# A change to a kernel

A Trainium2 kernel in raw Bass for eight cores. Each change is traced through the code before it is run; then its result is given, and at the end why.

## The inputs

From the reference program:

~~~python
D_MODEL = 1024
BATCH = 1
SEQ = 1024
DEPTH = 1
CHUNK = 64
D_MIX = D_MODEL
D_CONV = D_MIX // 2
CONV_WIDTH = 3
N_HEADS = 8
HEAD_DIM = (D_MIX - D_CONV) // N_HEADS
D_ATTN = N_HEADS * HEAD_DIM
ROT_DIM = HEAD_DIM // 4
ROPE_THETA = 500000.0
IDX_HEADS = 4
IDX_DIM = 64
IDX_ROT_DIM = IDX_DIM // 4
INDEX_TOPK = 256
Q_BLOCK = 128
EPS = 1e-6
SPLIT_SIZES = (
    D_CONV, D_CONV, D_CONV, D_CONV,
    D_ATTN, D_ATTN, D_ATTN, D_ATTN,
    IDX_HEADS * IDX_DIM, IDX_DIM, IDX_HEADS,
)
PROJ_DIM = sum(SPLIT_SIZES)
kernel_name = "hybrid_shortconv_dsa_sandwich"
_drawn_inputs = setup_inputs
def setup_inputs(seed: int = 0) -> dict:
    key = jax.random.key(seed)
    ks = jax.random.split(key, 7)
    x = jax.random.normal(ks[0], (BATCH, SEQ, D_MODEL), jnp.float32)
    norm_pre_g = 1.0 + 0.05 * jax.random.normal(ks[1], (DEPTH, D_MODEL), jnp.float32)
    w_in = jax.random.normal(ks[2], (DEPTH, D_MODEL, PROJ_DIM), jnp.float32) * (D_MODEL ** -0.5)
    conv_w = jax.random.normal(ks[3], (DEPTH, CONV_WIDTH, D_CONV), jnp.float32) * (CONV_WIDTH ** -0.5)
    w_out = jax.random.normal(ks[4], (DEPTH, D_MIX, D_MODEL), jnp.float32) * (D_MIX ** -0.5)
    norm_post_g = 1.0 + 0.05 * jax.random.normal(ks[5], (DEPTH, D_MODEL), jnp.float32)
    return {"x": x, "norm_pre_g": norm_pre_g, "w_in": w_in, "conv_w": conv_w,
            "w_out": w_out, "norm_post_g": norm_post_g}
def setup_inputs(seed=0):
    import zlib
    import numpy as np
    out = dict(_drawn_inputs(seed))
    spreads = {}
    factors = {}
    for name, (base, spread) in spreads.items():
        noise = np.random.default_rng([zlib.crc32(name.encode()), seed]).standard_normal(out[name].shape)
        drawn = base * np.exp(spread * noise) if base else spread * noise
        out[name] = __import__('jax').numpy.asarray(drawn.astype(out[name].dtype))
    for name, factor in factors.items():
        out[name] = (out[name] * factor).astype(out[name].dtype)
    return out
~~~

## The kernel

This version passes the check below. Parts that the changes do not touch are left out, as marked.

~~~python
from contextlib import ExitStack
import numpy as np
import concourse.bass as bass
from concourse import mybir
F32 = mybir.dt.float32
F32R = mybir.dt.float32r
BF16 = mybir.dt.bfloat16
F16 = mybir.dt.float16
I32 = mybir.dt.int32
I16 = mybir.dt.int16
U16 = mybir.dt.uint16
ALU = mybir.AluOpType
ACT = mybir.ActivationFunctionType
CORES = 8
BLOCK_OF_CORE = (0, 3, 4, 7, 1, 2, 5, 6)
P = 128
SEQ, DM = 1024, 1024
TILES = SEQ // P
KB = DM // P
HALF = 512
CHUNK = 64
TOPK = 256
HEADS, HD = 8, 64
IH = 4
ROT = 16
RH = ROT // 2
DC = 512
CB = DC // P
TAPS = 3
HALO = TAPS - 1
OWN = P + HALO
IQC = IH * HD + IH
PAIRS = HEADS // 2
BIG = 3.0e38
ADMIT, REFUSE = 3.4028235e38, -3.3895314e38
EPS = 1e-6
SCALE = HD ** -0.5
IDX_SCALE = (HD ** -0.5) * (IH ** -0.5)
BITS = 16
RANK0 = 2.0 * TOPK
WARM_UP = 11
K_UNITS = (0, 1, 2, 6)
Q_BLOCK, H_BLOCK, C_BLOCK, ZA_BLOCK, ZC_BLOCK, B_BLOCK = range(6)
BLOCK_COL = {"q": 4 * DC, "h": 0, "c": 2 * DC, "zc": 3 * DC, "b": DC, "za": 7 * DC}
Q_UNITS = (3, 4, 5, 7)
V_UNITS = tuple(range(8, 12))
OWN_UNITS = {0: Q_UNITS, **{b: tuple(range(8 + 4 * b, 12 + 4 * b)) for b in range(1, 6)}}
OUT_UNITS = tuple(range(32, 40))
CONV_UNITS = OWN_UNITS[H_BLOCK] + OWN_UNITS[C_BLOCK]
RING = 5
PLACES = (0, 1, 2, 3, 4, 0, 1, 3, 2, 4, 0, 3)
FIRST_TAIL = CONV_UNITS[-1] + 1
CONV_PLACES = (1, 2, 4, 0)
TAIL_PLACES = (6, 3, 1, 2, 4, 0, 5)
FIRST = 2 * P
def steps(text):
    names = [(word.rstrip(".0123456789"), word) for word in text.split()]
    return [(name, *(int(n) for n in word[len(name):].split(".") if n)) for name, word in names]
SP_STEPS = steps("""w20 w14 w15 w16 w17 w18 w19 w21 w22 w23 w24 w25 w26 w27 w28 w29 w30 w31 w32 w33 w34 w35 w36 w37 xr w38 w39""")
PE_STEPS = steps("""W1.0 W1.1 W1.2 W1.3 W2.0 W2.1 W2.2 W2.3 S0 W3.0 S1 W3.1 S2 T0 W3.2 W3.3 S3 T1 O0 W4.0 S4 W4.1 O1 W4.2 T2 W4.3 S5
T3 W5.0 W5.1 T4 O2 W5.2 O3 W5.3 S6 T5 Y S7 O4 T6 F0 O5 F1 T7 F2 O6 F3 O7 F4 F5 F6 F7""")
ACT_STEPS = steps("""h21 h22 h23 h24 h25 h26 e0 e1 h27 t0 e2 ta h28 t1 g0 o0 h29 e3 g1 h30 o1
h31 t2 g2 h32 tc e4 t3 g3 h33 h34 e5 o2 t4 g4 h35 o3 h36 h37 t5 g5 e6 o4 h38 t6 g6 e7 o5 t7 g7 h39 o6 o7""")
DVE_STEPS = steps("""u m0 m1 m2 p0 ga r0 r1 m3 p1 o0 r2 r3 o1 m4 p2 gz m5 p3 r4 r5 o2 p4 o3 gb m6 p5 yq
r6 m7 o4 p6 o5 r7 p7 o6 o7""")
POOL_UNITS = tuple(range(20, 40))
CONV_AFTER = 27
TASKS = {3: ["P"], 5: ["R4", "R5"], 6: ["R6", "R7"], 7: ["Q"], 11: ["B"], 13: ["V0"], 14: ["V1"], 15: ["V2"], 17: ["V3"],
         20: ["V4"], 23: ["V5"], 27: ["H20"], 30: ["V6"], 31: ["V7"]}
V_BANK = (0, 1, 2, 3, 4, 5, 6, 7)
IDX_BANKS = (0, 1, 2)
CONV_BANK = {H_BLOCK: 0, C_BLOCK: 4}
LOGITS = [(h, n) for h in range(IH) for n in range(2)]
def build(nc, t_in, out):
    ctx = ExitStack()
    base = [(nc.sbuf_base + 63) // 64 * 64]
    size = {F32: 4, F32R: 4, BF16: 2, F16: 2, I32: 4}
    def place(name, shape, dt, at=None):
        n = (size[dt] * int(np.prod(shape[1:])) + 31) // 32 * 32
        off = base[0] if at is None else at
        if at is None:
            base[0] += n
        assert off + n <= nc.sbuf_usable_end, (name, off, n, nc.sbuf_usable_end)
        return nc.alloc_sbuf_tensor_at(name, shape, dt, offset=off), off, off + n
    def sem(name):
        return ctx.enter_context(nc.semaphore(name))
    with ctx:
        xh, X, _ = place("xh", [P, KB, SEQ], F32R)
        xl, o_xl, x_end = place("xl", [P, KB, SEQ], F32R)
        xraw, _, _ = place("xraw", [P, KB, SEQ], F32, o_xl)
        KH, o_KH, _ = place("KH", [P, PAIRS, SEQ], F32R)
        KL, o_KL, _ = place("KL", [P, PAIRS, SEQ], F32R)
        rotG, _, _ = place("rotG", [P, SEQ], F32, o_KH + (PAIRS - 1) * 4 * SEQ)
        rotX, _, _ = place("rotX", [P, SEQ], F32, o_KH + (PAIRS - 2) * 4 * SEQ)
        Kf, _, _ = place("Kf", [P, PAIRS, SEQ], F32, o_KL)
        rows = [place(f"rows{t}", [P, DM], F32, (o_KH if t < 4 else o_KL) + 4 * DM * (t % 4))[0] for t in range(TILES)]
        diag, _, _ = place("diag", [P, TILES, P], F32, o_KL)
        VP, o_V, _ = place("VP", [P, TILES, HEADS, 2, HD], F32R)
        wlo, o_wlo, _ = place("wlo", [P, RING, 2 * HALF], F32R)
        wraw, _, _ = place("wraw", [P, RING, 2 * HALF], F32, o_wlo)
        whi, o_whi, _ = place("whi", [P, RING, 2 * HALF], F32R)
        whi_raw, _, _ = place("whi_raw", [P, RING, 2 * HALF], F32, o_whi)
        ident, _, _ = place("ident", [P, P], F32)
        ones, _, _ = place("ones", [P, P], F32)
        rbc, o_rbc, _ = place("rbc", [P, SEQ], F32)
        bias, _, o_high = place("bias", [P, SEQ], BF16, o_rbc)
        mE, _, _ = place("mE", [P, SEQ], BF16, o_rbc)
        mC, _, _ = place("mC", [P, SEQ], F16, o_high)
        junk_low, _, _ = place("junk_low", [P, SEQ], BF16, o_high)
        xo, o_xo, _ = place("xo", [P, 2, KB, P], F32R)
        xoh, xol = xo[:, 0, :, :], xo[:, 1, :, :]
        xg, _, _ = place("xg", [P, KB, OWN], F32)
        rotC, o_rot, _ = place("rotC", [P, SEQ], F32)
        rotS, _, _ = place("rotS", [P, SEQ], F32)
        QTh, _, _ = place("QTh", [P, PAIRS, P], F32R)
        QTl, _, _ = place("QTl", [P, PAIRS, P], F32R)
        key, o_key, _ = place("key", [P, SEQ], F32)
        kd, o_kd, _ = place("kd", [P, SEQ], F32)
        junk_high, _, _ = place("junk_high", [P, SEQ], BF16, o_kd)
        x_first, _, _ = place("x_first", [P, SEQ], F32, o_kd)
        kt, _, _ = place("kt", [P, SEQ], I32, o_kd)
        adm2, _, _ = place("adm2", [P, SEQ], F32, o_kd)
        more = ((o_key, o_kd), (o_rot, o_rot + 4 * SEQ))
        more_raw = [place(f"more_raw{a}", [P, 2 * HALF], F32, o)[0] for a, (o, _) in enumerate(more)]
        more_lo = [place(f"more_lo{a}", [P, 2 * HALF], F32R, o)[0] for a, (o, _) in enumerate(more)]
        more_hi = [place(f"more_hi{a}", [P, 2 * HALF], F32R, o)[0] for a, (_, o) in enumerate(more)]
        def small(name, n):
            return place(name, [P, n], F32)[0]
        gp = small("gp", KB)
        taps, _, _ = place("taps", [P, CB, TAPS], F32)
        r2_diag, r2b = small("r2_diag", OWN), small("r2b", OWN)
        cosq, sinq = small("cosq", RH), small("sinq", RH)
        stdT, rstd = small("stdT", TILES), small("rstd", TILES)
        ssT = small("ssT", TILES)
        own = rstd[:, TILES - 1:TILES]
        half_rstd, half_rstd2, halo_rstd2 = small("half_rstd", 1), small("half_rstd2", 1), small("halo_rstd2", 1)
        eps, zero = small("eps", 1), small("zero", 1)
        wI = small("wI", IH)
        cnt, below, ge, cm, cand = (small(n, 1) for n in ("cnt", "below", "ge", "cm", "cand"))
        need = small("need", 1)
        nmax, rsum, rinv = small("nmax", HEADS), small("rsum", HEADS), small("rinv", HEADS)
        sso, stdo, rstdo = small("sso", 4), small("stdo", 1), small("rstdo", 1)
        r1, r2 = small("r1", HEADS * RH), small("r2", HEADS * RH)
        wi2, _, e = place("wi2", [P, KB, P], F32R, o_V)
        kiraw, _, e = place("kiraw", [P, KB, HD], F32, e)
        iqh, o_iqh, e = place("iqh", [P, KB, IQC], F32R, e)
        iql, o_iql, e = place("iql", [P, KB, IQC], F32R, e)
        iqraw, _, _ = place("iqraw", [P, KB, IQC], F32, o_iql)
        kk, o_kk, e = place("kk", [P, SEQ], F32, e)
        assert e <= o_V + (TILES - 1) * 2 * 4 * DC
        ks, _, _ = place("ks", [P, SEQ], F32, o_KL + (PAIRS - 1) * 4 * SEQ)
        kc, _, _ = place("kc", [P, SEQ], F32, o_kd)
        kiH, _, e = place("kiH", [P, SEQ], F32R, o_V)
        rl, _, e = place("rl", [P, 2, HALF], F32, e)
        adm, _, e = place("adm", [P, SEQ], F32, e)
        qiH, _, e = place("qiH", [P, IH, P], F32R, e)
        qiL, _, e = place("qiL", [P, IH, P], F32R, e)
        iq, _, e = place("iq", [P, (IH + 1) * HD], F32, e)
        last_v = o_V + (TILES - 1) * 2 * 4 * DC
        assert e <= o_kk
        qs, _, _ = place("qs", [P, DC], F32, last_v)
        Pr, o_Pr, e = place("Pr", [P, 2, SEQ], F32, X)
        PT, o_PT, e = place("PT", [P, 2, TILES, 2, P], F32R, e)
        hT, _, e = place("hT", [P, CB, OWN], F32, e)
        u, _, e = place("u", [P, CB, OWN], F32, e)
        cv, _, e = place("cv", [P, CB, P], F32, e)
        cv1, _, e = place("cv1", [P, CB, P], F32, e)
        cv2, _, e = place("cv2", [P, CB, P], F32, e)
        tz, _, e = place("tz", [P, DC], F32, e)
        gz, _, e = place("gz", [P, DC], F32, e)
        ga, _, e = place("ga", [P, DC], F32, e)
        yf, _, e = place("yf", [P, PAIRS, P], F32, e)
        other, _, e = place("other", [P, 2, P], F32, e)
        yTh, _, e = place("yTh", [P, KB, P], F32R, e)
        yTl, _, e = place("yTl", [P, KB, P], F32R, e)
        assert e <= x_end
        oS, _, e = place("oS", [P, DM], F32, o_Pr)
        sqo, _, e = place("sqo", [P, DM], F32, e)
        xr, _, _ = place("xr", [P, DM], F32, o_xo)
        gP, _, _ = place("gP", [P, DM], F32, o_xo + 4 * DM)
        banks = ctx.enter_context(nc.psum_tensor("banks", [P, 8, HALF], F32))
        pb = [banks[:, b, :] for b in range(8)]
        names = """gp_loaded ki_tables_loaded rope_loaded tables_loaded xg_loaded xo_loaded adm_loaded adm2_loaded taps_loaded xr_loaded gP_loaded
            ki_swapped stored consts_ready ident_ready x_hi x_lo wi_hi wi_lo iqw_hi iqw_lo
            w_hi w_lo v_w_hi xg_ready row_squares first_hi first_lo std_ready rstd_ready
            diag_ready rbc_psum rbc_ready ki_psum ki_tmp ki_sum ki_rope ki_hi ki_lo iq_psum iq_ready iq_rope qiT_psum qi_hi qi_lo
            logit_psum relu_ready key_step cand_ready below_ready search_step kd_ready sel_step bias_ready
            k_half k_psum k_raw k_gathered k_rope k_hi k_lo own_unit own_psum q_ready q_rope qT_psum qT_hi qT_lo v_psum v_unit v_hi v_lo
            r2_built r2_psum r2_ready h_ready u_ready conv_step tz_ready gated y_conv s_psum s_masked p_ready t_psum
            t_hi t_lo p_inv ga_scaled o_psum o_other o_step o_summed y_attn gzT_psum yc_hi yc_lo ya_hi ya_lo out_unit out_psum out_sq out_step out_std out_scaled out_ready""".split()
        S = {n: sem(n) for n in names}
        row_loaded = [sem(f"row_loaded{t}") for t in range(TILES)]
        first_loaded = sem("first_loaded")
        x_loaded = [sem(f"x_loaded{k}") for k in range(KB)]
        x_first_loaded = [sem(f"x_first_loaded{n}") for n in range(2)]
        ki_w_loaded = [sem(f"ki_w_loaded{a}") for a in range(2)]
        iq_w_loaded = [sem(f"iq_w_loaded{a}") for a in range(2)]
        unit_loaded = [sem(f"unit_loaded{a}") for a in range(len(TAIL_PLACES))]
        second_loaded = [sem(f"second_loaded{a}") for a in range(RING)]
        k_back = [sem(f"k_back{a}") for a in range(PAIRS)]
        def v_parts(t):
            split = VP[:, t, :, :, :].rearrange("p (g r) s d -> p g (r s) d", r=2)
            return split[:, :, 0:4:3, :], split[:, :, 1:3, :]
        def v_psum(t):
            return pb[V_BANK[t]].rearrange("p (g s d) -> p g s d", s=2, d=HD)
        def junk_of(step):
            return junk_high if step < BITS else junk_low
        block = ctx.enter_context(nc.Block())
        def released(n):
            if n in K_UNITS:
                half, second = divmod(K_UNITS.index(n), 2)
                return (S["k_psum"], 4 * half + 4) if second else (S["k_half"], half + 1)
            if n in V_UNITS:
                return (S["v_unit"], n - V_UNITS[0] + 1) if n < V_UNITS[-1] else (S["v_psum"], TILES)
            if n in OUT_UNITS:
                return S["out_unit"], n - OUT_UNITS[0] + 1
            b, j = next((b, us.index(n)) for b, us in OWN_UNITS.items() if n in us)
            return (S["own_unit"], 3 * b + j + 1) if j < 3 else (S["own_psum"], b + 1)
        def place_of(n):
            if n in CONV_UNITS:
                return CONV_PLACES[CONV_UNITS.index(n) // 2]
            return PLACES[n] if n < len(PLACES) else TAIL_PLACES[(n - FIRST_TAIL) % len(TAIL_PLACES)]
        def in_hi_half(n):
            return n in CONV_UNITS and CONV_UNITS.index(n) % 2 == 1
        def unit_raw(n):
            a = place_of(n)
            if in_hi_half(n):
                return whi_raw[:, a, :]
            return wraw[:, a, :] if a < RING else more_raw[a - RING][:]
        def unit_lo(n):
            a = place_of(n)
            return wlo[:, a, :] if a < RING else more_lo[a - RING][:]
        def unit_hi(n):
            a = place_of(n)
            return whi[:, a, :] if a < RING else more_hi[a - RING][:]
        def unit_is_hi(n):
            if n in V_UNITS:
                return S["v_w_hi"], n - V_UNITS[0] + 1
            return S["w_hi"], sum(1 for m in range(n + 1) if m not in CONV_UNITS + V_UNITS)
        def unit_is_split(n):
            return S["w_lo"], sum(1 for m in range(n + 1) if m not in CONV_UNITS)
        def unit_arrived(n):
            if in_hi_half(n):
                return second_loaded[place_of(n)], 16
            return unit_loaded[place_of(n)], 16 * sum(1 for m in range(n + 1) if place_of(m) == place_of(n) and not in_hi_half(m))
        @block.sync
        def _(sp):
            def load_unit(n):
                if place_of(n) >= RING and n < FIRST_TAIL + len(TAIL_PLACES):
                    sp.wait_ge(*((S["bias_ready"], 1) if place_of(n) == RING else (S["k_rope"], 3)))
                elif n >= RING:
                    before = CONV_UNITS[0] if n in CONV_UNITS else n
                    sp.wait_ge(*released(max(m for m in range(before) if place_of(m) == place_of(n))))
                sp.dma_start(unit_raw(n), t_in["units"][n]).then_inc(unit_arrived(n)[0], 16)
            def load_x(k):
                sp.dma_start(xraw[:, k, :], t_in["xT"][k]).then_inc(x_loaded[k], 16)
# ... lines 257 to 288 left out
                def gather_k(b):
                    sp.wait_ge(S["k_raw"], 2 * b + 2)
                    for r in range(2):
                        to, of = 2 * ROT * b + ROT * r, HD * r
                        sp.dma_start(rotG[to:to + ROT, :], Kf[of:of + ROT, b, :]).then_inc(S["k_gathered"], 16)
                        sp.dma_start(rotX[to:to + RH, :], Kf[of + RH:of + ROT, b, :]).then_inc(S["k_gathered"], 16)
                        sp.dma_start(rotX[to + RH:to + ROT, :], Kf[of:of + RH, b, :]).then_inc(S["k_gathered"], 16)
                def scatter_k(b):
                    sp.wait_ge(S["k_rope"], 3)
                    for r in range(2):
                        of, to = 2 * ROT * b + ROT * r, HD * r
                        sp.dma_start(Kf[to:to + ROT, b, :], rotG[of:of + ROT, :]).then_inc(k_back[b], 16)
# ... lines 301 to 333 left out
        def _(pool):
# ... lines 335 to 342 left out
            def split_unit(n):
                pool.wait_ge(*unit_is_hi(n))
                g.tensor_tensor(unit_lo(n), unit_raw(n), unit_hi(n).bitcast(F32), ALU.subtract).then_inc(S["w_lo"], 1)
# ... lines 346 to 348 left out
            def rotate_k():
                pool.wait_ge(S["ki_tables_loaded"], 32)
                pool.wait_ge(S["tables_loaded"], 32)
                pool.wait_ge(S["k_gathered"], 16 * 6 * PAIRS)
                g.tensor_tensor(rotX[:], rotX[:], rotS[:], ALU.mult).then_inc(S["k_rope"], 1)
                g.tensor_tensor(rotG[:], rotG[:], rotC[:], ALU.mult).then_inc(S["k_rope"], 1)
                pool.wait_ge(S["k_rope"], 2)
                g.tensor_tensor(rotG[:], rotG[:], rotX[:], ALU.add).then_inc(S["k_rope"], 1)
            def split_k(b):
                if b == 0:
                    for back in k_back:
                        pool.wait_ge(back, 32)
                g.tensor_scalar(KH[:, b, :], Kf[:, b, :], 1.0, None, ALU.mult).then_inc(S["k_hi"], 1)
                pool.wait_ge(S["k_hi"], b + 1)
                g.tensor_tensor(KL[:, b, :], Kf[:, b, :], KH[:, b, :].bitcast(F32), ALU.subtract).then_inc(S["k_lo"], 1)
            split_unit(2)
            pool.wait_ge(S["ki_lo"], 2)
# ... lines 366 to 377 left out
            def convolve():
                done = S["conv_step"]
                pool.wait_ge(S["taps_loaded"], 16)
                pool.wait_ge(S["u_ready"], 1)
                for tap, to in ((2, cv), (1, cv1), (0, cv2)):
                    g.tensor_tensor(to[:], u[:, :, tap:tap + P], taps[:, :, tap:tap + 1].to_broadcast((P, CB, P)), ALU.mult).then_inc(done, 1)
                pool.wait_ge(done, 2)
                g.tensor_tensor(cv[:], cv[:], cv1[:], ALU.add).then_inc(done, 1)
                pool.wait_ge(done, 4)
                g.tensor_tensor(cv[:], cv[:], cv2[:], ALU.add).then_inc(done, 1)
# ... lines 388 to 392 left out
        def _(pe):
            mm = nc.tensor.matmul
            def three(acc, lh, ll, rh, rl_, first, last):
                mm(acc, lh, rh, start=first, stop=False)
                mm(acc, lh, rl_, start=False, stop=False)
                return mm(acc, ll, rh, start=False, stop=last)
            def k_job(cb, n, k, unit, kk_):
                wh = unit_hi(unit).rearrange("p (k c) -> p k c", k=4)[:, kk_, (cb % 2) * P:(cb % 2 + 1) * P]
                wl = unit_lo(unit).rearrange("p (k c) -> p k c", k=4)[:, kk_, (cb % 2) * P:(cb % 2 + 1) * P]
                cols = slice(n * HALF, (n + 1) * HALF)
                return three(pb[3 + 2 * (cb % 2) + n], wh, wl, xh[:, k, cols], xl[:, k, cols], k == 0, k == KB - 1)
            pe.wait_ge(S["ident_ready"], 2)
            for _ in range(WARM_UP):
                mm(pb[7][:, 0:P], ident[:], ident[:], start=True, stop=True)
            for k in range(KB):
                if k % 4 == 0:
                    pe.wait_ge(S["wi_lo"], k // 4 + 1)
                for n in range(2):
                    pe.wait_ge(S["x_lo"], 2 * k + n + 1 if k < 2 else k + 3)
                    cols = slice(n * HALF, (n + 1) * HALF)
                    mm(pb[n], wi2[:, k, :], xh[:, k, cols], start=(k == 0), stop=False)
                    i = mm(pb[n], wi2[:, k, :], xl[:, k, cols], start=False, stop=(k == KB - 1))
                    if k == KB - 1:
                        i.then_inc(S["ki_psum"], 1)
# ... lines 417 to 420 left out
                for cb in range(2):
                    for n in range(2):
                        i = k_job(cb, n, k, k // 4, k % 4)
                        if k == KB - 1:
                            i.then_inc(S["k_psum"], 1)
                        elif k == 3 and cb == n == 1:
                            i.then_inc(S["k_half"], 1)
            pe.wait_ge(S["consts_ready"], 1)
            pe.wait_ge(S["diag_ready"], 1)
            for n, b in enumerate((2, 7)):
                mm(pb[b], ones[:], diag[:, 4 * n:4 * n + 4, :].rearrange("p t s -> p (t s)"), start=True, stop=True).then_inc(S["rbc_psum"], 1)
            own_cols = slice(SEQ - P, SEQ)
            pe.wait_ge(S["rbc_ready"], 1)
            for k in range(KB):
                if k % 4 == 0:
                    pe.wait_ge(S["iqw_lo"], k // 4 + 1)
                acc = pb[2][:, 0:IQC]
                i = three(acc, xh[:, k, own_cols], xl[:, k, own_cols], iqh[:, k, :], iql[:, k, :], k == 0, k == KB - 1)
            i.then_inc(S["iq_psum"], 1)
            def own_unit(b, j, bank):
                n = OWN_UNITS[b][j]
                pe.wait_ge(*unit_is_split(n))
                hi, lo = unit_hi(n), unit_lo(n)
                for kk_ in range(2):
                    k = 2 * j + kk_
                    cols = slice(kk_ * HALF, (kk_ + 1) * HALF)
                    x_hi, x_lo = (xh[:, k, own_cols], xl[:, k, own_cols]) if b == Q_BLOCK else (xoh[:, k, :], xol[:, k, :])
                    i = three(pb[bank], x_hi, x_lo, hi[:, cols], lo[:, cols], k == 0, k == KB - 1)
                i.then_inc(S["own_unit"] if j < 3 else S["own_psum"], 1)
            def conv_unit(b, j):
                n = OWN_UNITS[b][j]
                pe.wait_ge(*unit_arrived(n))
                for k in (2 * j, 2 * j + 1):
                    for cb in range(CB):
                        cols = slice((k % 2) * HALF + cb * P, (k % 2) * HALF + (cb + 1) * P)
                        i = mm(pb[CONV_BANK[b] + cb][:, 0:OWN], unit_raw(n)[:, cols], xg[:, k, :], start=(k == 0), stop=(k == KB - 1))
                i.then_inc(S["own_unit"] if j < 3 else S["own_psum"], 1)
            def k_second(k):
                unit = K_UNITS[2 + k // 4]
                if k % 4 == 0:
                    pe.wait_ge(*unit_is_split(unit))
                for cb in (2, 3):
                    for n in range(2):
                        if k == 0:
                            pe.wait_ge(S["k_raw"], 2 * (cb - 2) + n + 1)
                        i = k_job(cb, n, k, unit, k % 4)
                        if k == KB - 1:
                            i.then_inc(S["k_psum"], 1)
                        elif k == 3 and cb == 3 and n == 1:
                            i.then_inc(S["k_half"], 1)
            def logits(j):
                h, n = LOGITS[j]
                if j >= 3:
                    pe.wait_ge(S["relu_ready"], j - 2)
                cols = slice(n * HALF, (n + 1) * HALF)
                mm(pb[IDX_BANKS[j % 3]], qiH[:, h, :], kiH[:, cols], start=True, stop=False)
                mm(pb[IDX_BANKS[j % 3]], qiL[0:HD, h, :], kiH[0:HD, cols], start=False, stop=True).then_inc(S["logit_psum"], 1)
            k_second(0)
            pe.wait_ge(S["iq_rope"], 6)
            for h in range(IH):
                i = nc.tensor.transpose(pb[2][:, h * P:(h + 1) * P], iq[:, h * HD:h * HD + P], ident[:])
            i.then_inc(S["qiT_psum"], 1)
            k_second(1)
            k_second(2)
            pe.wait_ge(S["ki_lo"], 2)
            pe.wait_ge(S["qi_hi"], 2)
            pe.wait_ge(S["qi_lo"], 1)
            for j in range(3):
                logits(j)
            k_second(3)
            pe.wait_ge(S["rbc_ready"], 2)
            own_unit(Q_BLOCK, 0, 7)
            for j in range(3, 6):
                logits(j)
            own_unit(Q_BLOCK, 1, 7)
            for j in range(6, len(LOGITS)):
                logits(j)
            own_unit(Q_BLOCK, 2, 7)
            for k in range(4, KB - 1):
                k_second(k)
            own_unit(Q_BLOCK, 3, 7)
            k_second(KB - 1)
            pe.wait_ge(S["q_rope"], 6)
            for b in range(PAIRS):
                i = nc.tensor.transpose(pb[7][:, b * P:(b + 1) * P], qs[:, b * P:(b + 1) * P], ident[:])
            i.then_inc(S["qT_psum"], 1)
            def v_step(t, k):
                b = V_BANK[t]
                if k == 0:
                    if b < 3:
                        pe.wait_ge(S["relu_ready"], len(LOGITS))
                    elif b < 7:
                        pe.wait_ge(S["k_raw"], b + 2)
                    else:
                        pe.wait_ge(S["r2_ready"], 1)
                tile_rows = slice(t * P, (t + 1) * P)
                n = V_UNITS[k // 2]
                if t == 0 and k % 2 == 0:
                    pe.wait_ge(*unit_is_split(n))
                cols = slice((k % 2) * HALF, (k % 2 + 1) * HALF)
                i = three(pb[b], xh[:, k, tile_rows], xl[:, k, tile_rows], unit_hi(n)[:, cols], unit_lo(n)[:, cols], k == 0, k == KB - 1)
                if k == KB - 1:
                    i.then_inc(S["v_psum"], 1)
                elif t == TILES - 1 and k % 2 == 1:
                    i.then_inc(S["v_unit"], 1)
            for n in range(4):
                for t in range(3):
                    for k in (2 * n, 2 * n + 1):
                        v_step(t, k)
            for t in range(3, TILES - 2):
                if t == 3:
                    pe.wait_ge(S["qT_lo"], 1)
                    pe.wait_ge(S["r2_built"], 2)
                    mm(pb[7][:, 0:OWN], ones[:], r2_diag[:], start=True, stop=True).then_inc(S["r2_psum"], 1)
                for k in range(KB):
                    v_step(t, k)
            for k in range(KB):
                for t in (TILES - 2, TILES - 1):
                    v_step(t, k)
            for kind, *at in PE_STEPS:
                a = at[0] if at else None
                if kind == "W":
                    j = at[1]
                    if a == H_BLOCK and j == 0:
                        pe.wait_ge(S["v_lo"], 4)
                        pe.wait_ge(S["xg_ready"], 1)
                    if a == C_BLOCK and j == 0:
                        pe.wait_ge(S["v_lo"], TILES)
                    if a == ZA_BLOCK and j == 0:
                        pe.wait_ge(S["u_ready"], 1)
                        pe.wait_ge(S["xo_loaded"], 32)
                    if a == ZC_BLOCK and j == 0:
                        pe.wait_ge(S["gated"], 1)
                    if a == B_BLOCK and j == 0:
                        pe.wait_ge(S["gated"], 2)
                    if a in CONV_BANK:
                        conv_unit(a, j)
                    else:
                        own_unit(a, j, 7)
                if kind == "S":
                    b0 = 5 * (a % 2)
                    blk, r = a // 2, HD * (a % 2)
                    if a == 0:
                        pe.wait_ge(S["qT_lo"], 1)
                    if a < 2:
                        pe.wait_ge(S["u_ready"] if a else S["h_ready"], 1)
                    pe.wait_ge(S["k_lo"], a // 2 + 1)
                    if a >= 2:
                        pe.wait_ge(S["s_masked"], a - 1)
                    for n in range(2):
                        cols = slice(n * HALF, (n + 1) * HALF)
                        i = three(pb[b0 + n], QTh[r:r + HD, blk, :], QTl[r:r + HD, blk, :], KH[r:r + HD, blk, cols], KL[r:r + HD, blk, cols], True, True)
                    i.then_inc(S["s_psum"], 1)
                if kind == "T":
                    pe.wait_ge(S["p_ready"], a + 1)
                    if a == 0:
                        pe.wait_ge(S["h_ready"], 1)
                    for hf in range(2):
                        if a >= 1:
                            pe.wait_ge(S["t_lo"], a)
                        for jj in range(4):
                            j = 4 * hf + jj
                            i = nc.tensor.transpose(pb[2 + hf][:, jj * P:(jj + 1) * P], Pr[:, a % 2, j * P:(j + 1) * P], ident[:])
                        i.then_inc(S["t_psum"], 1)
                if kind == "O":
                    pe.wait_ge(S["t_lo"], a + 1)
                    if a % 2:
                        pe.wait_ge(S["o_summed"], a)
                    elif a:
                        pe.wait_ge(S["ya_lo"], a // 2)
                    else:
                        pe.wait_ge(S["u_ready"], 1)
                        pe.wait_ge(S["v_lo"], TILES)
                    for j in range(TILES):
                        i = mm(pb[4][:, 0:2 * P], VP[:, j, a, :, :].rearrange("p s d -> p (s d)"),
                               PT[:, a % 2, j, :, :].rearrange("p s r -> p (s r)"), start=(j == 0), stop=(j == TILES - 1))
                    if a % 2:
                        pe.wait_ge(S["ga_scaled"], a + 1)
                        i = nc.tensor.transpose(pb[4][:, 2 * P:3 * P], ga[:, (a // 2) * P:(a // 2 + 1) * P], ident[:])
                    i.then_inc(S["o_psum"], 1)
                if kind == "Y":
                    pe.wait_ge(S["gated"], 3)
                    for b in range(CB):
                        i = nc.tensor.transpose(pb[7][:, b * P:(b + 1) * P], gz[:, b * P:(b + 1) * P], ident[:])
                    i.then_inc(S["gzT_psum"], 1)
                if kind == "F":
                    n = OUT_UNITS[a]
                    if a == 0:
                        pe.wait_ge(S["s_masked"], HEADS - 1)
                    pe.wait_ge(S["yc_lo"] if a < 4 else S["ya_lo"], 1 if a < 4 else a - 3)
                    pe.wait_ge(*unit_is_split(n))
                    for hf in range(2):
                        cols = slice(hf * HALF, (hf + 1) * HALF)
                        i = three(pb[hf], yTh[:, a, :], yTl[:, a, :], unit_hi(n)[:, cols], unit_lo(n)[:, cols], a == 0, a == KB - 1)
                        if a == KB - 1:
                            i.then_inc(S["out_psum"], 1)
                    if a < KB - 1:
                        i.then_inc(S["out_unit"], 1)
        @block.scalar
        def _(act):
            A = nc.scalar.activation
            def round_unit(n):
                act.wait_ge(*unit_arrived(n))
                A(unit_hi(n), unit_raw(n), ACT.Copy).then_inc(S["v_w_hi"] if n in V_UNITS else S["w_hi"], 1)
            nc.scalar.preload_act_table(ACT.Sqrt)
            act.wait_ge(S["gp_loaded"], 16)
            def round_ki(a):
                act.wait_ge(ki_w_loaded[a], 16)
                A(wi2[:, 4 * a:4 * a + 4, 0:HD], kiraw[:, 4 * a:4 * a + 4, :], ACT.Copy).then_inc(S["wi_hi"], 1)
            for k in range(KB):
                if k == 0:
                    for n in range(2):
                        cols = slice(n * HALF, (n + 1) * HALF)
                        act.wait_ge(x_first_loaded[n], 16)
                        A(xh[:, 0, cols], x_first[:, cols], ACT.Copy, scale=gp[:, 0:1]).then_inc(S["x_hi"], 1)
                        if n == 0:
                            round_ki(0)
                    act.wait_ge(first_loaded, 16)
                    A(whi[:, 0, 0:FIRST], wraw[:, 0, 0:FIRST], ACT.Copy).then_inc(S["first_hi"], 1)
                if k == 1:
                    act.wait_ge(x_loaded[1], 16)
                    for n in range(2):
                        cols = slice(n * HALF, (n + 1) * HALF)
                        A(xh[:, 1, cols], xraw[:, 1, cols], ACT.Copy, scale=gp[:, 1:2]).then_inc(S["x_hi"], 1)
                    act.wait_ge(*unit_arrived(0))
                    A(whi[:, 0, FIRST:], wraw[:, 0, FIRST:], ACT.Copy).then_inc(S["w_hi"], 1)
                if k >= 2:
                    act.wait_ge(x_loaded[k], 16)
                    A(xh[:, k, :], xraw[:, k, :], ACT.Copy, scale=gp[:, k:k + 1]).then_inc(S["x_hi"], 1)
                if k == 3:
                    round_ki(1)
                    round_unit(1)
            for t in range(TILES):
                act.wait_ge(row_loaded[t], 16)
                A(rows[t][:], rows[t][:], ACT.Square, accum_out=ssT[:, t:t + 1]).then_inc(S["row_squares"], 1)
            act.wait_ge(S["consts_ready"], 1)
            act.wait_ge(S["row_squares"], TILES)
            A(stdT[:], ssT[:], ACT.Sqrt, bias=eps[:], scale=1.0 / DM).then_inc(S["std_ready"], 1)
            nc.scalar.preload_act_table(ACT.Exp)
            for a in range(2):
                act.wait_ge(iq_w_loaded[a], 16)
                A(iqh[:, 4 * a:4 * a + 4, :], iqraw[:, 4 * a:4 * a + 4, :], ACT.Copy).then_inc(S["iqw_hi"], 1)
            round_unit(2)
            for n, b in enumerate((2, 7)):
                act.wait_ge(S["rbc_psum"], n + 1)
                A(rbc[:, n * HALF:(n + 1) * HALF], pb[b], ACT.Copy).then_inc(S["rbc_ready"], 1)
            for n in range(2):
                act.wait_ge(S["ki_psum"], n + 1)
                A(ks[0:HD, n * HALF:(n + 1) * HALF], pb[n][HD:P, :], ACT.Copy).then_inc(S["ki_tmp"], 1)
            for n in (3, 4, 5):
                round_unit(n)
            act.wait_ge(S["iq_psum"], 1)
            act.wait_ge(S["rstd_ready"], 1)
            A(iq[:, 0:IH * HD], pb[2][:, 0:IH * HD], ACT.Copy, scale=own)
            A(wI[:], pb[2][:, IH * HD:IQC], ACT.Copy, scale=own).then_inc(S["iq_ready"], 1)
            round_unit(6)
            act.wait_ge(S["qiT_psum"], 1)
            A(qiH[0:HD, :, :].rearrange("p h s -> p (h s)"), pb[2][0:HD, :], ACT.Copy).then_inc(S["qi_hi"], 1)
            act.wait_ge(S["qi_hi"], 1)
            A(qiH[HD:P, :, :], qiH[0:HD, :, :].bitcast(F32), ACT.Copy).then_inc(S["qi_hi"], 1)
            act.wait_ge(S["ki_rope"], 3)
            for n in range(2):
                cols = slice(n * HALF, (n + 1) * HALF)
                A(kiH[0:HD, cols], kk[0:HD, cols], ACT.Copy).then_inc(S["ki_hi"], 1)
            for j, (h, n) in enumerate(LOGITS):
                act.wait_ge(S["logit_psum"], j + 1)
                if j >= 2:
                    act.wait_ge(S["key_step"], j - 1)
                A(rl[:, j % 2, :], pb[IDX_BANKS[j % 3]], ACT.Relu, scale=IDX_SCALE).then_inc(S["relu_ready"], 1)
            for n in (7, 8, 9):
                round_unit(n)
            def task(s):
                if s[0] == "H":
                    round_unit(int(s[1:]))
                if s == "P":
                    act.wait_ge(S["own_psum"], 1)
                    A(qs[:], pb[7], ACT.Copy, scale=own).then_inc(S["q_ready"], 1)
                if s == "B":
                    act.wait_ge(S["r2_psum"], 1)
                    A(r2b[:], pb[7][:, 0:OWN], ACT.Copy).then_inc(S["r2_ready"], 1)
                if s[0] == "Q":
                    act.wait_ge(S["qT_psum"], 1)
                    A(QTh[:].rearrange("p b s -> p (b s)"), pb[7], ACT.Copy).then_inc(S["qT_hi"], 1)
                if s[0] == "V":
                    t = int(s[1:])
                    act.wait_ge(S["v_psum"], t + 1)
                    A(v_parts(t)[0], v_psum(t), ACT.Copy, scale=rstd[:, t:t + 1]).then_inc(S["v_hi"], 1)
            def count(step, src):
                act.wait_ge(S["cand_ready"], step + 1 + (step >= BITS))
                A(junk_of(step)[:, HALF:SEQ], src, ACT.Sign, scale=-1.0, bias=cand[:], accum_out=below[:]).then_inc(S["below_ready"], 1)
            act.wait_ge(S["key_step"], 12)
            for step in range(2 * BITS + 1):
                for s in TASKS.get(step, ()):
# ... lines 714 to 720 left out
                if step == 2 * BITS - 1:
# ... lines 722 to 724 left out
                    A(junk_low[:], key[:], ACT.Sign, scale=-1.0, bias=cand[:], accum_out=below[:]).then_inc(S["below_ready"], 1)
            for kind, *at in ACT_STEPS:
                a = at[0] if at else None
                if kind == "v":
                    task(f"V{a}")
                if kind == "h":
                    round_unit(a)
                if kind == "ta":
                    act.wait_ge(S["own_psum"], ZA_BLOCK + 1)
                    A(tz[:], pb[7], ACT.Tanh, scale=half_rstd[:]).then_inc(S["tz_ready"], 1)
# ... lines 735 to 738 left out
                if kind == "e":
                    act.wait_ge(S["s_masked"], a + 1)
                    A(Pr[:, a % 2, :], Pr[:, a % 2, :], ACT.Exp, bias=nmax[:, a:a + 1], scale=-1.0, accum_out=rsum[:, a:a + 1]).then_inc(S["p_ready"], 1)
                if kind == "t":
# ... lines 743 to 752 left out
                if kind == "g":
                    mine = slice(a * HD, (a + 1) * HD)
                    act.wait_ge(S["gated"], 1)
                    act.wait_ge(S["p_inv"], 2 * a + 2)
                    A(ga[:, mine], ga[:, mine], ACT.Copy, scale=rinv[:, a:a + 1]).then_inc(S["ga_scaled"], 1)
            nc.scalar.preload_act_table(ACT.Sqrt)
            act.wait_ge(S["t_lo"], HEADS)
# ... lines 760 to 768 left out
        def _(dve):
            V = nc.vector
            def rotate(src, heads, st):
# ... lines 772 to 774 left out
                x1, x2 = v[:, :, 0:RH], v[:, :, RH:ROT]
                a, b = (r[:, 0:heads * RH].rearrange("p (h d) -> p h d", d=RH) for r in (r1, r2))
                V.tensor_tensor(a, x2, s, ALU.mult).then_inc(st, 1)
                V.tensor_tensor(b, x1, s, ALU.mult).then_inc(st, 1)
# ... lines 779 to 785 left out
            def rest_of_ki(a):
                dve.wait_ge(S["wi_hi"], a + 1)
                V.tensor_tensor(wi2[:, 4 * a:4 * a + 4, HD:P], kiraw[:, 4 * a:4 * a + 4, :], wi2[:, 4 * a:4 * a + 4, 0:HD].bitcast(F32), ALU.subtract).then_inc(S["wi_lo"], 1)
            def rest_of_x(k, raw, cols):
                return V.scalar_tensor_tensor(xl[:, k, cols], raw, gp[:, k:k + 1], xh[:, k, cols].bitcast(F32), ALU.mult, ALU.subtract)
# ... lines 791 to 823 left out
            def scale_k(j):
                b, n = divmod(j, 2)
                cols = slice(n * HALF, (n + 1) * HALF)
                dve.wait_ge(S["k_psum"], j + 1)
                dve.wait_ge(S["rbc_ready"], n + 1)
                V.tensor_tensor(Kf[:, b, cols], pb[3 + 2 * (b % 2) + n], rbc[:, cols], ALU.mult).then_inc(S["k_raw"], 1)
            def scale_h():
                dve.wait_ge(S["own_psum"], H_BLOCK + 1)
                dve.wait_ge(S["r2_ready"], 1)
                V.tensor_tensor(hT[:], banks[:, 0:CB, 0:OWN], r2b[:].unsqueeze(1).to_broadcast((P, CB, OWN)), ALU.mult).then_inc(S["h_ready"], 1)
            def rest_of_v(t):
                hi, lo = v_parts(t)
                dve.wait_ge(S["v_hi"], t + 1)
                for s in range(2):
                    i = V.scalar_tensor_tensor(lo[:, :, s, :], v_psum(t)[:, :, s, :], rstd[:, t:t + 1], hi[:, :, s, :].bitcast(F32), ALU.mult, ALU.subtract)
                i.then_inc(S["v_lo"], 1)
# ... lines 840 to 859 left out
            KEY_STEP = S["key_step"]
# ... lines 861 to 878 left out
            def task(s):
                if s[0] == "R":
                    scale_k(int(s[1:]))
                if s[0] == "V":
                    rest_of_v(int(s[1:]))
                if s == "P":
                    dve.wait_ge(S["q_ready"], 1)
                    dve.wait_ge(S["iq_rope"], 6)
                    rotate(qs[:], HEADS, S["q_rope"])
                if s[0] == "Q":
                    dve.wait_ge(S["qT_hi"], 1)
                    V.tensor_tensor(QTl[:].rearrange("p b s -> p (b s)"), pb[7], QTh[:].bitcast(F32).rearrange("p b s -> p (b s)"), ALU.subtract).then_inc(S["qT_lo"], 1)
            SM = S["search_step"]
            sm = 0
            V.memset(cand[:], -0.5).then_inc(S["cand_ready"], 1)
            for step in range(2 * BITS + 1):
# ... lines 895 to 919 left out
                V.tensor_scalar(cand[:], ge[:], width, cm[:], ALU.mult, ALU.add).then_inc(S["cand_ready"], 1)
            last = S["cand_ready"], 2 * BITS + 2
            at = 3 * 2 * BITS
            st = S["sel_step"]
            dve.wait_ge(*last)
            V.tensor_scalar(mE[:], key[:], cand[:], None, ALU.is_equal).then_inc(st, 1)
            dve.wait_ge(st, at + 1)
# ... lines 927 to 937 left out
            V.scalar_tensor_tensor(bias[:], mE[:], -BIG, adm2[:], ALU.mult, ALU.min).then_inc(S["bias_ready"], 1)
            for kind, *at in DVE_STEPS:
                a = at[0] if at else None
                if kind == "v":
                    rest_of_v(a)
                if kind == "u":
                    dve.wait_ge(S["own_psum"], C_BLOCK + 1)
                    dve.wait_ge(S["h_ready"], 1)
                    V.tensor_tensor(u[:], banks[:, CB:2 * CB, 0:OWN], hT[:], ALU.mult).then_inc(S["u_ready"], 1)
                if kind == "ga":
                    dve.wait_ge(S["tz_ready"], 1)
                    V.scalar_tensor_tensor(ga[:], tz[:], 1.0, pb[7], ALU.add, ALU.mult).then_inc(S["gated"], 1)
                if kind == "gz":
                    dve.wait_ge(S["tz_ready"], 2)
                    V.scalar_tensor_tensor(gz[:], tz[:], 1.0, pb[7], ALU.add, ALU.mult).then_inc(S["gated"], 1)
                if kind == "gb":
                    dve.wait_ge(S["own_psum"], B_BLOCK + 1)
                    dve.wait_ge(S["gated"], 2)
                    V.scalar_tensor_tensor(gz[:], pb[7], half_rstd2[:], gz[:], ALU.mult, ALU.mult).then_inc(S["gated"], 1)
                if kind == "m":
                    b0 = 5 * (a % 2)
                    dve.wait_ge(S["s_psum"], a + 1)
                    if a == 0:
                        dve.wait_ge(S["bias_ready"], 1)
                    if a >= 2:
                        dve.wait_ge(S["t_psum"], 2 * (a - 1))
                    V.tensor_tensor_reduce(Pr[:, a % 2, :], banks[:, b0:b0 + 2, :].rearrange("p b s -> p (b s)"), bias[:],
                                           -SCALE, BIG, ALU.add, ALU.min, nmax[:, a:a + 1]).then_inc(S["s_masked"], 1)
                if kind == "r":
                    dve.wait_ge(S["p_ready"], a + 1)
# ... lines 968 to 974 left out
                if kind == "o":
# ... lines 976 to 981 left out
                    if a % 2:
# ... lines 983 to 987 left out
                        V.tensor_tensor(yTl[:, 4 + pair, :], pb[4][:, 3 * P:4 * P], yTh[:, 4 + pair, :].bitcast(F32), ALU.subtract).then_inc(S["ya_lo"], 1)
                if kind == "yq":
                    dve.wait_ge(S["gzT_psum"], 1)
                    dve.wait_ge(S["conv_step"], 5)
# ... lines 992 to 1012 left out
def kernel(x, norm_pre_g, w_in, conv_w, w_out, norm_post_g):
# ... lines 1014 to 1026 left out
    xT = np.ascontiguousarray(xs.T.reshape(KB, P, SEQ))
    keys = [[wp[:, 4 * a:4 * a + 4, 5 * DC + half * 2 * P:5 * DC + (half + 1) * 2 * P] for a in range(2)] for half in range(2)]
    blocks = [[wp[:, 2 * j:2 * j + 2, c0:c0 + DC] for j in range(4)] for c0 in (BLOCK_COL["q"], 6 * DC, *(BLOCK_COL[b] for b in ("h", "c", "za", "zc", "b")))]
    units = keys[0] + keys[1][:1] + blocks[0][:3] + keys[1][1:] + blocks[0][3:] + [u for b in blocks[1:] for u in b]
# ... lines 1031 to 1041 left out
    for c in BLOCK_OF_CORE:
        r = slice(c * P, (c + 1) * P)
        behind = SEQ - r.stop
        def own_last(a):
            return np.concatenate([np.zeros(a.shape[:-1] + (behind,), np.float32), a[..., 0:r.stop]], axis=-1)
# ... lines 1047 to 1052 left out
        })
    nc = bacc.Bacc("TRN2", target_bir_lowering=False, num_devices=CORES)
    aps = {n: nc.dram_tensor(n, a.shape, mybir.dt.from_np(a.dtype), kind="ExternalInput").ap() for n, a in maps[0].items()}
    out = nc.dram_tensor("out", (P, DM), F32, kind="ExternalOutput").ap()
# ... lines 1057 to 1060 left out
~~~

## The check

Each version is built for the chip and then run in the instruction-level simulator with its race detector on. The run must end, and the outputs must be finite and agree with the reference within bounds. A version can fail by a data race, a semaphore race, a deadlock, NaN or inf, wrong values, a read of memory that it has not written, or a refusal by the build. The simulator fills memory that was never written with NaN and refuses most reads of bytes that still belong to an earlier tile.

## Change 1, to the kernel above

~~~diff
--- before.py
+++ after.py
@@ -57,12 +57,11 @@
     names = [(word.rstrip(".0123456789"), word) for word in text.split()]
     return [(name, *(int(n) for n in word[len(name):].split(".") if n)) for name, word in names]
 SP_STEPS = steps("""w20 w14 w15 w16 w17 w18 w19 w21 w22 w23 w24 w25 w26 w27 w28 w29 w30 w31 w32 w33 w34 w35 w36 w37 xr w38 w39""")
-PE_STEPS = steps("""W1.0 W1.1 W1.2 W1.3 W2.0 W2.1 W2.2 W2.3 S0 W3.0 S1 W3.1 S2 T0 W3.2 W3.3 S3 T1 O0 W4.0 S4 W4.1 O1 W4.2 T2 W4.3 S5
-T3 W5.0 W5.1 T4 O2 W5.2 O3 W5.3 S6 T5 Y S7 O4 T6 F0 O5 F1 T7 F2 O6 F3 O7 F4 F5 F6 F7""")
-ACT_STEPS = steps("""h21 h22 h23 h24 h25 h26 e0 e1 h27 t0 e2 ta h28 t1 g0 o0 h29 e3 g1 h30 o1
-h31 t2 g2 h32 tc e4 t3 g3 h33 h34 e5 o2 t4 g4 h35 o3 h36 h37 t5 g5 e6 o4 h38 t6 g6 e7 o5 t7 g7 h39 o6 o7""")
-DVE_STEPS = steps("""u m0 m1 m2 p0 ga r0 r1 m3 p1 o0 r2 r3 o1 m4 p2 gz m5 p3 r4 r5 o2 p4 o3 gb m6 p5 yq
-r6 m7 o4 p6 o5 r7 p7 o6 o7""")
+PE_STEPS = steps("""W1.0 W1.1 W1.2 W1.3 W2.0 W2.1 W2.2 W2.3 S0 W3.0 W3.1 S1 T0 W3.2 W3.3 T1 O0 W4.0 W4.1 S2 T2 O1 W4.2 W4.3 T3 O2
+W5.0 W5.1 S3 W5.2 W5.3 T4 O3 Y T5 O4 F0 F1 T6 O5 F2 F3 T7 O6 F4 F5 O7 F6 F7""")
+ACT_STEPS = steps("""h21 h22 h23 h24 e0 e1 h25 t0 e2 ta h26 t1 g0 g1 o0 e3 h27 h28 t2 o1 h29 e4 g2 tc h30 t3 e5 g3 o2 h31 h32 g4 t4 h33
+e6 o3 g5 h34 t5 h35 o4 e7 h36 g6 t6 h37 o5 g7 t7 h38 o6 h39 o7""")
+DVE_STEPS = steps("""u m0 m1 m2 p0 r0 ga r1 m3 p1 o0 m4 p2 o1 r2 gz m5 p3 o2 r3 r4 gb m6 p4 o3 r5 yq m7 p5 o4 r6 p6 o5 r7 p7 o6 o7""")
 POOL_UNITS = tuple(range(20, 40))
 CONV_AFTER = 27
 TASKS = {3: ["P"], 5: ["R4", "R5"], 6: ["R6", "R7"], 7: ["Q"], 11: ["B"], 13: ["V0"], 14: ["V1"], 15: ["V2"], 17: ["V3"],
@@ -558,19 +557,19 @@
                     else:
                         own_unit(a, j, 7)
                 if kind == "S":
-                    b0 = 5 * (a % 2)
-                    blk, r = a // 2, HD * (a % 2)
                     if a == 0:
                         pe.wait_ge(S["qT_lo"], 1)
-                    if a < 2:
-                        pe.wait_ge(S["u_ready"] if a else S["h_ready"], 1)
-                    pe.wait_ge(S["k_lo"], a // 2 + 1)
-                    if a >= 2:
-                        pe.wait_ge(S["s_masked"], a - 1)
+                        pe.wait_ge(S["u_ready"], 1)
+                    pe.wait_ge(S["k_lo"], a + 1)
+                    if a >= 1:
+                        pe.wait_ge(S["s_masked"], 2 * a)
                     for n in range(2):
                         cols = slice(n * HALF, (n + 1) * HALF)
-                        i = three(pb[b0 + n], QTh[r:r + HD, blk, :], QTl[r:r + HD, blk, :], KH[r:r + HD, blk, cols], KL[r:r + HD, blk, cols], True, True)
-                    i.then_inc(S["s_psum"], 1)
+                        for q, k, first, last in ((QTh, KH, True, False), (QTh, KL, False, False), (QTl, KH, False, True)):
+                            for half in range(2):
+                                r = HD * half
+                                i = mm(pb[5 * half + n], q[r:r + HD, a, :], k[r:r + HD, a, cols], start=first, stop=last)
+                    i.then_inc(S["s_psum"], 2)
                 if kind == "T":
                     pe.wait_ge(S["p_ready"], a + 1)
                     if a == 0:
~~~

### Trace

1. The diff, hunk by hunk.
   - `PE_STEPS`: S0..S7 become S0..S3, and the T, O, W and F steps are reordered. Banks 0 to 7 are touched.
   - `ACT_STEPS`: the same kinds of step (h, e, t, g, o, ta, tc) in a new order.
   - `DVE_STEPS`: the same kinds (u, m, p, r, o, ga, gz, gb, yq) in a new order.
   - The PE `S` branch: one step computes heads 2a and 2a+1. Waits are `u_ready` 1 at a=0, `k_lo` a+1, and `s_masked` 2a for a>=1. Twelve matmuls go into banks 0, 1, 5, 6, and `s_psum` rises by 2.

2. S operands. Half 0 reads QTh/QTl/KH/KL rows 0:64 and half 1 reads rows 64:128 of pair a. With a in 0..3, `q[r:r + HD, a, :]` stays inside PAIRS=4. For n=0 the order is bank 0, 5, 0, 5, 0, 5, and for n=1 it is 1, 6, 1, 6, 1, 6. Is this a collision of row tiles? The Trainium skill's PSUM page says that two row tiles must not write one bank × quadrant at once; here neighbouring tiles always take different banks. Each bank gets start once, then two adds. The products hh, hl, lh equal those of `three`. The numbers are unchanged.

3. The one increment. `i.then_inc(S["s_psum"], 2)` sits on the last matmul, in bank 6. Does it cover bank 1? The TensorE page states that MATMULs start and complete in program order, so all twelve are done. `m` waits for `s_psum` a+1: m0 needs 1 and m1 needs 2, both met by S0; m6 and m7 need 7 and 8, met by S3. Only PE increments it here, so the jump is harmless.

4. Reuse of banks.
   - S0 needs banks 0 and 1 free of `scale_h` reads and banks 5 and 6 free of the `u` read. `u` itself waits for `h_ready`, so `u_ready` 1 covers both.
   - S1 waits for `s_masked` 2 (m0, m1), S2 for 4, S3 for 6. Banks 0, 1 and 5, 6 have been read each time.
   - F0 writes banks 0 and 1 and waits for `s_masked` 7, that is m6, their last reader. m7 reads only banks 5 and 6. This closes.

5. Pr and PT slots. m2 waits for `t_psum` 2, given by T0; m7 waits for 12, given by T5. Each T comes after the O two heads before it: O1 before T3, O2 before T4, O3 before T5, O4 before T6, O5 before T7. The exact waits of the ACT `t` steps are in lines left out.

6. Units. w27 reuses unit 20's place (W3.0), w28 W3.1, w31 W4.0, w32 W4.1, w39 F0. In ACT order h27 and h28 come after e3, by when W3.3 has run (ta needed it). h31 comes after PE's W4.0. h39 follows t7, whose T7 is behind F0. W4.3 needs h27, which precedes tc. No cycle appears in the unit loads, subject to the partly hidden Pool order.

7. First trips over the queues.
   - ACT e0 and e1 need m0 and m1, given by S0. PE runs W3.0, W3.1, S1, T0 (`p_ready` 1). DVE m2 has `s_psum` 4 and `t_psum` 2. ACT t0 and e2 go, and ta gets W3.3.
   - T1 needs `t_lo` 1 from p0. g0 needs `p_inv` 2 and `gated` 1; g1 needs `p_inv` 4. DVE runs `r0 ga r1` before `m3 p1 o0`, so both g steps are met before either o0.
   - O1 needs `t_lo` 2 (p1), `o_summed` 1 (DVE o0) and `ga_scaled` 2 (g1, already issued). It passes.

8. Middle trips. S2 needs m3; T2 needs e2 and p1. DVE runs `m4 p2 o1 r2 gz`. ACT runs `t2 o1 h29 e4 g2 tc h30 t3 e5`. g2 needs `p_inv` 6, that is r2, behind DVE o1; ACT o1 is already ahead of g2, so this passes. T3 needs `t_lo` 3 (p2). m5 needs `t_psum` 8 from T3, and e5 follows it. O2 needs `ya_lo` 1 from DVE o1.

9. Next on ACT is `e5 g3 o2`; next on DVE is `m5 p3 o2 r3 r4`. Who lets g3 through? `act.wait_ge(S["p_inv"], 2 * a + 2)` with a=3 asks for 8. The wait for head a is 2a+2, so each `r` gives two increments: r0, r1 and r2 give 6. The missing two come from r3, which is behind DVE o2. ACT therefore stands at g3 until DVE has passed o2.

10. Does DVE o2 need ACT o2? The bodies of both `o` steps are left out. Printed evidence: `other` is a [P, 2, P] buffer. The O matmul uses 128 stationary columns, V's hi and lo parts, so a head's hi products and its lo products lie on different halves of the partitions in bank 4. Adding them needs a move across partitions. The semaphores run `o_psum o_other o_step o_summed`, and `o_summed` is counted per head (O3 waits for 3), so even heads are summed too. ACT has an `o` step for every head, which fits the copy into `other` that raises `o_other`, with the DVE sum waiting for it. On that reading DVE o2 waits for ACT o2, ACT o2 is queued behind g3, g3 waits for r3, and r3 is queued behind DVE o2. That is a cycle.

11. Does the earlier order keep a rule here? For each g(x) ahead of ACT o(y), r(x) is ahead of DVE o(y): g3 before ACT o2 with r3 before DVE o1; g4 before o3 with r4 before o2; g7 before o6 with r7 before o6. In the new order the other pairs keep it as well: g4 before o3 with r4 before o3, g5 before o4 with r5 before o4, g6 before o5 with r6 before o5, g7 before o6 with r7 before o6. Only g3 against o2 breaks it.

12. Could another engine break the cycle? PE issues O2 after T3, then W5.0, W5.1, S3 (`s_masked` 6, m5 done), W5.2 and W5.3. T4 then waits for `p_ready` 5 (e4 done) and `t_lo` 4 (p3), which passes. O3 waits for `o_summed` 3, which is DVE o2. Pool has no r or o work visible. ScalarE and VectorE queues are strict FIFO per the Trainium skill's PSUM page, so neither o2 nor r3 can overtake.

13. Weighing. Bank reuse, the pair increment and the row tiling hold. The fault expected first is the stop at head 3: ACT at g3 for `p_inv` 8 while DVE sits at o2 for ACT's copy. It does not depend on timing. What remains uncertain is the hidden body of the `o` steps; if DVE's o did not wait for ACT's, the version would likely pass. The forecast is a deadlock.

Verdict before the run: it deadlocks (chance of passing: 12 in 100).

### Result

The version deadlocked.

~~~text
DeadlockException: Deadlock detected!
simulate(): machine quiescent with 33 timeline(s) still parked — deadlock:
  core 0 I-1293: parked on SemWait { wait: SyncWait { sync_type: semaphore, id: 122, ant_name: Some("w_lo"), wait_mode: sem_ge_imm, wait_value: Some(24), wait_reg: None }, receive_overhead_ns: 29 }
  core 0 I-1740: parked on SemWait { wait: SyncWait { sync_type: semaphore, id: 187, ant_name: Some("p_inv"), wait_mode: sem_ge_imm, wait_value: Some(8), wait_reg: None }, receive_overhead_ns: 8 }
  core 0 I-2319: parked on SemWait { wait: SyncWait { sync_type: semaphore, id: 190, ant_name: Some("o_other"), wait_mode: sem_ge_imm, wait_value: Some(3), wait_reg: None }, receive_overhead_ns: 7 }
[cut]
~~~

## Trying a fix

Steps 9 to 12 found this fault. `p_inv` 8 is ACT's g3, `o_other` 3 fits DVE's o2, and `w_lo` 24 is PE's W5.3, which needs h31 queued behind g3. The visible message is cut. Issuing ACT's o2 before g3 supplies the missing copy.

~~~diff
--- before.py
+++ after.py
@@ -60,5 +60,5 @@
 PE_STEPS = steps("""W1.0 W1.1 W1.2 W1.3 W2.0 W2.1 W2.2 W2.3 S0 W3.0 W3.1 S1 T0 W3.2 W3.3 T1 O0 W4.0 W4.1 S2 T2 O1 W4.2 W4.3 T3 O2
 W5.0 W5.1 S3 W5.2 W5.3 T4 O3 Y T5 O4 F0 F1 T6 O5 F2 F3 T7 O6 F4 F5 O7 F6 F7""")
-ACT_STEPS = steps("""h21 h22 h23 h24 e0 e1 h25 t0 e2 ta h26 t1 g0 g1 o0 e3 h27 h28 t2 o1 h29 e4 g2 tc h30 t3 e5 g3 o2 h31 h32 g4 t4 h33
+ACT_STEPS = steps("""h21 h22 h23 h24 e0 e1 h25 t0 e2 ta h26 t1 g0 g1 o0 e3 h27 h28 t2 o1 h29 e4 g2 tc h30 t3 e5 o2 g3 h31 h32 g4 t4 h33
 e6 o3 g5 h34 t5 h35 o4 e7 h36 g6 t6 h37 o5 g7 t7 h38 o6 h39 o7""")
 DVE_STEPS = steps("""u m0 m1 m2 p0 r0 ga r1 m3 p1 o0 m4 p2 o1 r2 gz m5 p3 o2 r3 r4 gb m6 p4 o3 r5 yq m7 p5 o4 r6 p6 o5 r7 p7 o6 o7""")
~~~

O2 needs no g3, so ACT o2 can run, DVE passes o2 and r3, and g3 gets `p_inv` 8. Then h31 frees W5.3, gb and T4, while O3 still finds `ga_scaled` 4. Counts and buffers are unchanged. Following g4 to g7 through the queues shows no second cycle. The left-out `o` and `t` bodies remain the risk. Chance of passing: 91 in 100.

The patched version passed the check.

The run confirms that the patched version ends and passes the check; it was not run on a chip. The run executes the `o` bodies, but they are not printed, and the reading of `o_other` rests on them. The patch cures the fault and adds no wait. It gives up only the chance for g3 to run before ACT's o2; the paired heads and the rest of the new order stay. Putting r3 ahead of o2 in `DVE_STEPS` would break this cycle as well.

## Why change 1 failed

The deciding rule is strict FIFO on ScalarE and VectorE, from the Trainium skill's PSUM page; the order comes from the step lists. The kernel before the change also had g3 ahead of ACT's o2, but its `DVE_STEPS` had `r2 r3 o1`, which put r3 ahead of the Vector o2. On a chip neither queue could pass its wait either, so the run would likely end in a timeout (not run).

The trace in hindsight. Steps 9 and 10 decided it, and step 11's recount of the pairs holds.

One step is false. Step 12 lets PE go through "W5.2 and W5.3. T4 then waits for" its operands, and has O3 wait for `o_summed` 3. W5.3 uses unit 31, and h31 comes after g3 and o2 on ACT, so PE does not reach T4 or O3. The cycle stands without it.

Step 9's two increments per `r` and step 10's copy rested on left-out lines. The printed waits fit both, and the pass after g3 and o2 changed places supports the order that they imply.

To carry over. When step lists of two in-order engines are reordered, check for each wait ahead of a hand-over step on one engine that its producer on the other engine does not stand behind the step that needs that hand-over. Here this is g(x) ahead of ACT o(y) against r(x) and the Vector o(y).
